# A change to a kernel

A Trainium2 kernel in Tile for eight cores. Each change is traced through the code before it is run; then its result is given, and at the end why.

## The inputs

From the reference program:

~~~python
D_MODEL = 1024
BATCH = 1
SEQ = 256
DEPTH = 2
N_META = 16
LEAD = 128
HG_WIDTH = 512
HG_HEADS = 4
HG_DK = 128
HG_DV = 128
HG_CHUNK = 64
DA_WIDTH = 512
DA_HEADS = 4
DA_DQK = 64
DA_DV = 128
Q_BLOCK = 128
REL_BUCKETS = 32
REL_MAX_DIST = 128
D_FF_DENSE = 2816
N_EXPERTS = 8
TOP_K = 2
D_FF_EXPERT = 3584
MOE_BLOCK = 128
EPS = 1e-6
NEG = -1e30
LB_MAX = 0.999
MIX_WIDTH = HG_WIDTH + DA_WIDTH
W_IN_COLS = 4 * HG_WIDTH + 2 * (DA_HEADS * 2 * DA_DQK) + DA_HEADS * DA_DV
N_DENSE = (DEPTH + 1) // 2
N_MOE = DEPTH // 2
kernel_name = 'hybrid_hgrn2_diffattn_moe'
_drawn_inputs = setup_float32
def setup_float32(seed: int = 0) -> dict:
    key = jax.random.key(0)
    ks = jax.random.split(key, 20)
    f32 = jnp.float32
    nrm = lambda k, shape, scale: jax.random.normal(k, shape, f32) * scale
    gain = lambda k, shape: 1.0 + 0.02 * jax.random.normal(k, shape, f32)
    return {
        'x': nrm(ks[0], (BATCH, SEQ, D_MODEL), 1.0),
        'meta': nrm(ks[1], (N_META, D_MODEL), 1.0),
        'rel_bias': nrm(ks[2], (REL_BUCKETS, DA_HEADS), 0.5),
        'norm_mix': gain(ks[3], (DEPTH, D_MODEL)),
        'w_in': nrm(ks[4], (DEPTH, D_MODEL, W_IN_COLS), D_MODEL ** -0.5),
        'hg_lb_logits': nrm(ks[5], (DEPTH, HG_WIDTH), 0.5),
        'hg_norm_w': gain(ks[6], (DEPTH, HG_DV)),
        'da_lambda': nrm(ks[7], (DEPTH, 4, DA_DQK), 0.1),
        'da_subln_w': gain(ks[8], (DEPTH, DA_DV)),
        'w_out': nrm(ks[9], (DEPTH, MIX_WIDTH, D_MODEL), MIX_WIDTH ** -0.5),
        'norm_ffn': gain(ks[10], (DEPTH, D_MODEL)),
        'dense_w1': nrm(ks[11], (N_DENSE, D_MODEL, D_FF_DENSE), D_MODEL ** -0.5),
        'dense_w3': nrm(ks[12], (N_DENSE, D_MODEL, D_FF_DENSE), D_MODEL ** -0.5),
        'dense_w2': nrm(ks[13], (N_DENSE, D_FF_DENSE, D_MODEL), D_FF_DENSE ** -0.5),
        'moe_router': nrm(ks[14], (N_MOE, D_MODEL, N_EXPERTS), D_MODEL ** -0.5),
        'moe_w1': nrm(ks[15], (N_MOE, N_EXPERTS, D_MODEL, D_FF_EXPERT), D_MODEL ** -0.5),
        'moe_w3': nrm(ks[16], (N_MOE, N_EXPERTS, D_MODEL, D_FF_EXPERT), D_MODEL ** -0.5),
        'moe_w2': nrm(ks[17], (N_MOE, N_EXPERTS, D_FF_EXPERT, D_MODEL), D_FF_EXPERT ** -0.5),
        'final_norm': gain(ks[18], (D_MODEL,)),
    }
def setup_float32(seed=0):
    import zlib
    import numpy as np
    out = dict(_drawn_inputs(seed))
    spreads = {}
    factors = {'hg_norm_w': 8.956,
     'final_norm': 24.375,
     'da_subln_w': 3.466,
     'hg_lb_logits': 3.027,
     'norm_ffn': 3.079}
    for name, (base, spread) in spreads.items():
        noise = np.random.default_rng([zlib.crc32(name.encode()), seed]).standard_normal(out[name].shape)
        drawn = base * np.exp(spread * noise) if base else spread * noise
        out[name] = jnp.asarray(drawn.astype(out[name].dtype))
    for name, factor in factors.items():
        out[name] = (out[name] * factor).astype(out[name].dtype)
    return out
def setup_inputs():
    return {k: jnp.asarray(v).astype(jnp.bfloat16) for k, v in setup_float32(0).items()}
~~~

## The kernel

This version passes the check below. Parts that the changes do not touch are left out, as marked.

~~~python
import math
import numpy as np
import concourse.bass as bass
from concourse import mybir
BF = mybir.dt.bfloat16
F16 = mybir.dt.float16
F32 = mybir.dt.float32
U32 = mybir.dt.uint32
U8 = mybir.dt.uint8
ACT = mybir.ActivationFunctionType
OP = mybir.AluOpType
AX = mybir.AxisListType
GROUPS = [list(range(8))]
ALL = ("core_a", "core_b", "hbm")
EPS = 1e-6
T = 272
W = 544
def input_shard_spec():
    return {
        "dense_w1": (None, None, ALL),
        "dense_w3": (None, None, ALL),
        "dense_w2": (None, ALL, None),
        "moe_w1": (None, ALL, None, None),
        "moe_w3": (None, ALL, None, None),
        "moe_w2": (None, ALL, None, None),
    }
def const_tables():
# ... lines 28 to 35 left out
    mk = np.tile(np.concatenate([m.astype(np.float64) for m in ms], axis=1), (4, 1))
# ... lines 37 to 39 left out
    S, X = i[:, None], i[None, :]
# ... lines 41 to 63 left out
def bc(ap, shape):
    return ap.to_broadcast(shape)
def kernel(tc, ins, outs):
# ... lines 67 to 71 left out
    gbase = pid * 128 + 1536 + (pid // 4) * 1024
    tabs = [nc.inline_tensor(a, name=f"tab{i}") for i, a in enumerate(const_tables())]
    ids = nc.inline_tensor(np.repeat(np.arange(8, dtype=np.float32)[:, None], 128, axis=1).copy(), name="etab")
    bias_scr = nc.dram_tensor("bias_scr", [1, W], BF)
    from contextlib import ExitStack
    es = ExitStack()
    per = es.enter_context(tc.sbuf_pool(name="per", bufs=1))
# ... lines 79 to 83 left out
    fr = fs.enter_context(tc.sbuf_pool(name="fr", bufs=1))
    def bank(dt=F32):
        if dt == F32:
            return pp.tile([128, 512], F32, name="b", tag="b")
        return pp.tile([128, 1024], dt, name="bh", tag="b")
    def mm(o, l, r, st=True, sp=True):
        return nc.tensor.matmul(o, lhsT=l, rhs=r, start=st, stop=sp)
    dma = nc.sync.dma_start
    gdma = nc.gpsimd.dma_start
    def table_set(name):
        nc.scalar.preload_act_table_set({"ln": "natural_log_exp_and_others", "tanh": "exp_and_others", "silu": "silu_and_others", "rsq": "abs_reciprocal_sqrt_and_small"}[name])
    table_set("ln")
    xt = fr.tile([128, 2, 1024], BF, name="xt", tag="s0")
    xm = fr.tile([128, 1024], BF, name="xm", tag="act")
    xo = fr.tile([34, 1024], BF, name="xo", tag="xo")
    idt = per.tile([128, 128], F16, name="idt")
    seg = fr.tile([128, 11, 128], F16, name="seg")
    segb = fr.tile([128, 11, 128], U8, name="segb", tag="tmp")
    aux = per.tile([128, 576], F16, name="aux")
    auxb = fr.tile([128, 576], U8, name="auxb", tag="un")
    oht = fr.tile([33, W], F16, name="oht")
    rows = fr.tile([32, 128], BF, name="rows")
    rows2 = fr.tile([6, 128], BF, name="rows2")
    relb = fr.tile([33, 4], BF, name="relb")
    lamt = fr.tile([1, 2, 4, 64], BF, name="lamt")
    nc.vector.memset(xm[0:112, :], 0.0)
    nc.vector.memset(relb[32:33, :], -1e30)
    dma(out=xm[112:128, :], in_=ins["meta"][:, :])
    dma(out=xt[:, 0, :], in_=ins["x"][0, 0:128, :])
    dma(out=xt[:, 1, :], in_=ins["x"][0, 128:256, :])
    dma(out=idt[:], in_=tabs[0][:, :])
    dma(out=segb[:], in_=tabs[1][:, :].rearrange("p (k t) -> p k t", t=128))
    gdma(out=rows[0:16, :], in_=ins["norm_mix"][:, :].rearrange("l (c p) -> (l c) p", p=128))
    gdma(out=rows[16:32, :], in_=ins["norm_ffn"][:, :].rearrange("l (c p) -> (l c) p", p=128))
    gdma(out=relb[0:32, :], in_=ins["rel_bias"][:, :])
    gdma(out=oht[:], in_=tabs[3][:, :])
    gdma(out=rows2[0:2, :], in_=ins["hg_norm_w"][:, :])
    gdma(out=rows2[2:4, :], in_=ins["da_subln_w"][:, :])
    ident_b = per.tile([128, 128], BF, name="ident_b")
    nc.gpsimd.tensor_copy(ident_b[:], idt[:])
    ident = idt[:]
    lmask = aux[:, 0:192]
# ... lines 126 to 128 left out
    def load_win(l, hooks):
        if l == 1:
            w = fr.tile([128, 8, 512], BF, name="win", tag="win")
            src = ins["w_in"][1].rearrange("(c p) f -> p c f", p=128)
            f_, q_, v_, g_ = [(w[:, :, 128 * k:128 * k + 128], src[:, :, bass.ds(gbase if k == 3 else wbase + 512 * k, 128)]) for k in (1, 0, 2, 3)]
            return w, (f_,), (q_, g_, v_)
        w = fr.tile([128, 8, 512], BF, name="win", tag="win")
        src = ins["w_in"][l].rearrange("(c p) f -> p c f", p=128)
        cols = lambda j: src[:, :, bass.ds(wbase + 512 * j, 128)]
        first = dma(out=w[:, :, 128:256], in_=cols(1))
        dma(out=rows2[4:6, :], in_=ins["hg_lb_logits"][:, bass.ds(head * 128, 128)])
        dma(out=w[:, :, 0:128], in_=cols(0))
        dma(out=w[:, :, 384:512], in_=src[:, :, bass.ds(gbase, 128)])
        hooks[0]()
        dma(out=w[:, :, 256:384], in_=cols(2))
        return w, first
    onet = per.tile([128, 1], BF, name="onet")
    nc.vector.memset(onet[:], 1.0 / 128)
    ones128 = onet[:, 0:1].to_broadcast([128, 128])
    epst = per.tile([128, 1], F32, name="epst")
    nc.vector.memset(epst[:], EPS)
    ss = fr.tile([128, 4], F32, name="ss")
    s3 = fr.tile([128, 3], F32, name="s3")
    nc.vector.memset(s3[:], 1.0)
    onek = per.tile([128, 1], BF, name="onek")
    nc.vector.memset(onek[:], 1.0 / 1024)
    ones1k = onek[:, 0:1].to_broadcast([128, 128])
    onesh = per.tile([128, 128], F16, name="onesh")
    nc.vector.memset(onesh[:], 1.0)
    wps = wp.tile([128, 512], F32, name="wps")
    def warm(n, w=512):
        for _ in range(n):
            mm(wps[:, 0:w], ones128, onet[:, 0:1].to_broadcast([128, w]))
    def rstd_from(dst, src, scale, tmp):
        nc.scalar.activation(tmp, src, ACT.Ln, bias=epst[0:dst.shape[0], :], scale=scale)
        nc.scalar.activation(dst, tmp, ACT.Exp, scale=-0.5)
    rb = fr.tile([33, 1], BF, name="rb")
    bsb = fr.tile([1, W], BF, name="bsb", tag="V")
    bps = [bank(), bank()]
    bias = [fr.tile([nq, nk], BF, name=f"bias{i}") for i, (nq, nk) in enumerate([(16, 16), (128, 144), (128, 272)])]
    junk = fr.tile([128, 1024], BF, name="junk", tag="s2")
    junk2 = fr.tile([128, 512], BF, name="junk2", tag="s1")
    nc.scalar.activation(junk[96:128, :], xm[96:128, :], ACT.Square, accum_out=s3[96:128, 2:3])
    for b in range(2):
        nc.scalar.activation(junk[:, 0:512], xt[:, b, 0:512], ACT.Square, accum_out=ss[:, 2 * b:2 * b + 1])
        nc.vector.scalar_tensor_tensor(out=junk2[:], in0=xt[:, b, 512:1024], scalar=1.0, in1=xt[:, b, 512:1024], op0=OP.mult, op1=OP.mult, accum_out=ss[:, 2 * b + 1:2 * b + 2])
    nc.vector.tensor_tensor(out=s3[:, 0:2], in0=ss[:, 0:4:2], in1=ss[:, 1:4:2], op=OP.add)
    nc.vector.tensor_copy(rb[:], relb[:, bass.ds(head, 1)])
    rs0 = fr.tile([128, 3], F32, name="rs0")
    lnt = fr.tile([128, 3], F32, name="lnt")
    vps = bank(BF)
    vec = per.tile([128, 38], F32, name="vec")
    def bias_out():
        warm(9)
        nc.tensor.transpose(vps[:, 0:32], rows[:], ident_b[0:32, 0:32])
        for hh in range(2):
            mm(bps[hh][0:1, 0:272], rb[:], oht[:, hh * 272:(hh + 1) * 272])
        rstd_from(rs0[:], s3[:], 1.0 / 1024, lnt[:])
        nc.scalar.activation(bsb[:, 0:272], bps[0][0:1, 0:272], ACT.Copy)
        nc.scalar.activation(bsb[:, 272:544], bps[1][0:1, 0:272], ACT.Copy)
        dma(out=bias_scr[:, :], in_=bsb[:])
    def bias_in():
        for t, q0 in ((bias[2], 144), (bias[1], 16), (bias[0], 0)):
            sap = bias_scr[:, :]
            dma(out=t[:], in_=bass.AP(tensor=sap.tensor, offset=272 - q0 - t.shape[0], ap=[[1, t.shape[0]], [1, t.shape[1]]]))
    win = [load_win(0, (bias_out, bias_in))[0], None]
    dma(out=auxb[:], in_=tabs[2][:, :])
    dma(out=xo[0:2, :], in_=ins["meta"][bass.ds(pid * 2, 2), :])
    dma(out=xo[2:34, :], in_=ins["x"][0, bass.ds(pid * 32, 32), :])
    bias_in()
    wout = [fr.tile([128, 1024], BF, name="wout0")]
    wobase = pid * 128
    dma(out=wout[0][:], in_=ins["w_out"][0, bass.ds(wobase, 128), :])
    d1 = fr.tile([128, 8, 352], BF, name="d1", tag="d1")
    d3 = fr.tile([128, 8, 352], BF, name="d3", tag="d3")
    d2 = fr.tile([128, 3, 1024], BF, name="d2")
    dma(out=d1[:], in_=ins["dense_w1"][0].rearrange("(c p) f -> p c f", p=128))
    dma(out=d3[:], in_=ins["dense_w3"][0].rearrange("(c p) f -> p c f", p=128))
    dma(out=d2[:, 0:2, :], in_=ins["dense_w2"][0, 0:256, :].rearrange("(c p) f -> p c f", p=128))
    dma(out=d2[0:96, 2, :], in_=ins["dense_w2"][0, 256:352, :])
    NG = 7
    w1g, w3g, w2g = [], [], []
    s1 = ins["moe_w1"][0, 0].rearrange("(c p) f -> p c f", p=128)
    s3 = ins["moe_w3"][0, 0].rearrange("(c p) f -> p c f", p=128)
    s2 = ins["moe_w2"][0, 0].rearrange("(c p) f -> p c f", p=128)
    chunks = []
    for g in range(NG):
        for lst, s_, nm_ in ((w1g, s1, "m1"), (w3g, s3, "m3")):
            t = w13.tile([128, 8, 512], BF, name=f"{nm_}_{g}")
# ... lines 218 to 221 left out
    tick = per.tile([128, 16], F32, name="tick")
    def hold(d):
        tc.add_manual_dep(d.ins, anchor[0].ins.name, mybir.DependencyInfo(mybir.DependencyClass.Sync, mybir.DependencyReason.DATA))
    def burst(n):
        for i in range(min(n, len(chunks))):
            o, src = chunks.pop(0)
            d = dma(out=o, in_=src)
            if i == 0 and anchor[0] is not None:
                hold(d)
    Qs = fr.tile([128, 10, T], F16, name="Qs")
    Ks = fr.tile([128, 9, T], F16, name="Ks")
    def rsqrt_to(dst, src):
        nc.scalar.activation(dst, src, ACT.Abs_reciprocal_sqrt, bias=epst[0:dst.shape[0], :])
    warm(3)
    dgx = fr.tile([128, 2, 128], F16, name="dgx", tag="sq2")
    dgm = fr.tile([128, 16], F16, name="dgm")
# ... lines 238 to 240 left out
    nc.vector.tensor_scalar(dgm[:], ident[:, 112:128], rs0[:, 2:3], None, OP.mult)
    gdma(out=lamt[:], in_=ins["da_lambda"][:, :, :].unsqueeze(0))
    nc.gpsimd.tensor_copy(seg[:], segb[:])
    SS = fr.tile([128, 2, 128], F16, name="SS")
    nc.gpsimd.memset(Ks[:, 2:6, :], 0.0)
    nc.gpsimd.memset(Qs[:, 1:6, :], 0.0)
    nc.gpsimd.memset(SS[:], 0.0)
    fnt = per.tile([128, 256], BF, name="fnt")
    fsrc = ins["final_norm"][:]
    gdma(out=fnt[:], in_=bass.AP(tensor=fsrc.tensor, offset=0, ap=[[256, 4], [0, 32], [1, 256]]))
    et = per.tile([128, 1], F32, name="et")
    gdma(out=et[:], in_=ids[bass.ds(pid, 1), :].rearrange("o p -> p o"))
    rt = per.tile([128, 8, 8], BF, name="rt")
    gdma(out=rt[:], in_=ins["moe_router"][0].rearrange("(c p) e -> p c e", p=128))
    nc.gpsimd.tensor_copy(aux[:], auxb[:])
    uT = fr.tile([128, 8, T], F16, name="uT", tag="uT")
    for c in range(8):
        ps = bank()
        cs = slice(c * 128, (c + 1) * 128)
        for b in range(2):
            mm(ps[:, 16 + 128 * b:144 + 128 * b], xt[:, b, cs], dgx[:, b, :])
        mm(ps[:, 0:16], xm[:, cs], dgm[:])
        if c % 2 == 0:
            nc.vector.tensor_scalar(uT[:, c, :], ps[:, 0:T], vec[:, c:c + 1], None, OP.mult)
        else:
            nc.scalar.activation(uT[:, c, :], ps[:, 0:T], ACT.Copy, scale=vec[:, c:c + 1])
    vps2 = bank(BF)
    nc.tensor.transpose(vps2[:, 0:6], rows2[:], ident_b[0:6, 0:6])
    nc.vector.tensor_copy(vec[:, 32:38], vps2[:, 0:6])
    lbd = fr.tile([128, 1], F32, name="lbd")
    lth = fr.tile([128, 1], F32, name="lth")
    lb = fr.tile([128, 2], F32, name="lb")
    lk = fr.tile([128, 2], F32, name="lk")
    lp = fr.tile([1, 2, 2, 64], F32, name="lp", tag="gc")
    ls = fr.tile([1, 2, 2], F32, name="ls")
    le = fr.tile([1, 2, 2], F32, name="le")
    nl1 = fr.tile([1, 2], F32, name="nl1")
    onef = fr.tile([1, 1], F32, name="onef")
    nlam = fr.tile([128, 2], F32, name="nlam")
    LI = [0.8 - 0.6 * math.exp(-0.3 * l) for l in range(2)]
    hgw = vec[:, 32:34]
    def gate_floor():
        nc.vector.tensor_tensor(out=lbd[:], in0=vec[:, 37:38], in1=vec[:, 36:37], op=OP.subtract)
        nc.vector.tensor_scalar(lbd[:], lbd[:], 80.0, -80.0, OP.min, OP.max)
        nc.scalar.activation(lth[:], lbd[:], ACT.Exp, scale=-1.0)
        nc.scalar.activation(lth[:], lth[:], ACT.Ln, bias=1.0)
        nc.vector.memset(lb[:], 0.0)
        nc.scalar.activation(lb[:, 1:2], lth[:], ACT.Exp, scale=-1.0)
        nc.vector.tensor_scalar(lb[:, 1:2], lb[:, 1:2], 0.999, 0.0, OP.min, OP.max)
        nc.scalar.activation(lk[:], lb[:], ACT.Ln, bias=1.0, scale=-1.0)
    def lambdas():
        nc.vector.tensor_tensor(out=lp[:], in0=lamt[:, :, 0:4:2, :], in1=lamt[:, :, 1:4:2, :], op=OP.mult)
        nc.vector.tensor_reduce(ls[:], lp[:], AX.X, OP.add)
        nc.scalar.activation(le[:], ls[:], ACT.Exp)
        nc.vector.memset(onef[:], 1.0)
        nc.vector.tensor_tensor(out=nl1[:], in0=le[:, :, 1], in1=le[:, :, 0], op=OP.subtract)
        for l in range(2):
            nc.vector.tensor_scalar(nl1[:, l:l + 1], nl1[:, l:l + 1], -LI[l], None, OP.add)
    def proj(ps, w, u, raw, c0=0, c1=8, xonly=True):
        for c in range(c0, c1):
            if raw is None:
                mm(ps[:, 0:T], w[:, c, :], u[:, c, :], c == 0, c == 7)
            elif xonly:
                mm(ps[:, 16:T].rearrange("p (r t) -> p r t", r=8), w[:, c, :], raw(c)[:, :, 2:34], c == 0, c == 7)
            else:
                mm(ps[:, 0:T].rearrange("p (r t) -> p r t", r=8), w[:, c, :], raw(c), c == 0, c == 7)
    def proj_v(ps, w, u, blocks=(0, 1, 2)):
        for i in blocks:
            t0, n = ((0, 16), (16, 128), (144, 128))[i]
            for c in range(8):
                mm(ps[0:n, i * 128:(i + 1) * 128], u[:, c, t0:t0 + n], w[:, c, :], c == 0, c == 7)
    def natural(dst, ps, l):
        if l == 0:
            return [(dst[:], ps[:, 0:T])]
        v = ps[:, 0:T].rearrange("p (r s) -> p r s", r=8)
        return [(dst[:, 16:T].rearrange("p (r t) -> p r t", r=8), v[:, :, 2:34]), (dst[:, 0:16].rearrange("p (r t) -> p r t", r=8), v[:, :, 0:2])]
    def mixer(l, w, u, oN, S, raw=None):
        q0 = 0 if l == 0 else 16
        V = fr.tile([128, 3, 128], F16, name="V", tag="V")
        ST = fr.tile([128, 3, 128], F16, name="ST", tag="ST")
        STm = fr.tile([16, T], F16, name="STm", tag="STm")
        gw = fr.tile([128, T], F32, name="gw", tag="gw")
        with tc.If(pid < 4) as cmp:
            psf, psq, psg, psv = bank(), bank(), bank(), bank()
            wf, wq = w[:, :, 128:256], w[:, :, 0:128]
            if l:
                proj(psf, wf, u, raw, 0, 4, False)
                proj(psq, wq, u, raw, 0, 2)
                proj(psf, wf, u, raw, 4, 8, False)
                proj(psq, wq, u, raw, 2, 8)
            else:
                proj(psf, wf, u, raw, 0, 8, False)
                proj(psq, wq, u, raw)
            proj(psg, w[:, :, 384:512], u, raw, 0, 8 if l else 4)
            f32t = lambda nm_: fr.tile([128, T], F32, name=nm_, tag=nm_)
            xc, e1, qc, gc = f32t("xc"), f32t("e1"), f32t("qc"), f32t("gc")
            nl = fr.tile([128, T], F16, name="nl", tag="nl")
            for o, s_ in natural(xc, psf, l):
                nc.vector.tensor_scalar(o, s_, 80.0, -80.0, OP.min, OP.max)
            nc.vector.tensor_scalar(qc[:, q0:], psq[:, q0:T], -80.0, None, OP.max)
            nc.scalar.activation(e1[:], xc[:], ACT.Exp, scale=-1.0)
            L = f32t("L")
            if l == 0:
                nc.scalar.activation(nl[:], e1[:], ACT.Ln, bias=1.0)
                nc.scalar.activation(L[:], e1[:], ACT.Ln, bias=1.0)
            else:
                nc.scalar.activation(L[:], e1[:], ACT.Ln, bias=1.0)
                nc.scalar.activation(e1[:], e1[:], ACT.Ln, bias=1.0, scale=lb[:, l:l + 1])
                nc.vector.tensor_tensor(out=nl[:], in0=L[:], in1=e1[:], op=OP.subtract)
            nc.vector.tensor_tensor(out=xc[:], in0=xc[:], in1=L[:], op=OP.add)
            if l:
                nc.vector.tensor_scalar(gc[:, q0:], psg[:, q0:T], -80.0, None, OP.max)
            pst = bank(F16)
            if l:
                proj_v(psv, w[:, :, 256:384], u, (1, 0))
            nc.tensor.transpose(pst[0:16, 0:128], nl[:, 0:16], ident)
            for b in range(2):
                nc.tensor.transpose(pst[:, 128 + 128 * b:256 + 128 * b], nl[:, 16 + 128 * b:144 + 128 * b], ident)
            if l == 0:
                proj(psg, w[:, :, 384:512], u, raw, 4, 8)
            else:
                proj_v(psv, w[:, :, 256:384], u, (2,))
            LF = fr.tile([128, 3, 128], F16, name="LF", tag="LF")
            nc.vector.tensor_copy(LF[:, 1:3, :], pst[:, 128:384].rearrange("p (b d) -> p b d", b=2))
            nc.vector.tensor_copy(LF[0:16, 0, :], pst[0:16, 0:128])
            if l == 0:
                nc.vector.tensor_scalar(gc[:, q0:], psg[:, q0:T], -80.0, None, OP.max)
            nc.scalar.activation(qc[:, q0:], qc[:, q0:], ACT.Exp, scale=-1.0)
            nc.scalar.activation(qc[:, q0:], qc[:, q0:], ACT.Ln, bias=1.0)
            nc.scalar.activation(qc[:, q0:], qc[:, q0:], ACT.Exp, scale=-1.0)
            nc.scalar.activation(Ks[:, 0, :], xc[:], ACT.Exp, scale=-1.0, bias=lk[:, 1:2] if l else 0.0)
            if l:
                nc.scalar.activation(gc[:, q0:], gc[:, q0:], ACT.Exp, scale=-1.0)
            nc.vector.tensor_tensor(out=Qs[:, 0, q0:], in0=qc[:, q0:], in1=psq[:, q0:T], op=OP.mult)
            if l:
                nc.vector.tensor_copy(V[:, 1:3, :], psv[:, 128:384].rearrange("p (b d) -> p b d", b=2))
                nc.vector.tensor_copy(V[0:16, 0, :], psv[0:16, 0:128])
            E = fr.tile([128, 9, T], F16, name="E", tag="s0")
            segf = seg[:].rearrange("p k t -> p (k t)")
            for lo in (0, 4):
                for b in range(2):
                    ps = bank()
                    if lo == 0:
                        mm(ps[:], LF[:, 1 + b, :], segf[:, 0:512])
                    elif b == 0:
# ... lines 386 to 388 left out
                        mm(ps[:, 384:512], LF[:, 2, :], seg[:, 8, :])
                    t0 = 16 + 128 * b
                    nc.scalar.activation(E[:, lo:lo + 4, t0:t0 + 128], ps[:].rearrange("p (k t) -> p k t", k=4), ACT.Exp, scale=-1.0)
                if lo == 0:
                    ps = bank()
                    mm(ps[:, 16:144], LF[:, 1, :], seg[:, 8, :])
                    mm(ps[:, 144:272], LF[:, 1, :], seg[:, 9, :], True, False)
                    mm(ps[:, 144:272], LF[:, 2, :], seg[:, 8, :], False, True)
                    mm(ps[:, 0:16], LF[0:16, 0, :], seg[0:16, 7, 0:16])
                    nm4 = 4 if l == 0 else 0
                    for k in range(nm4):
                        mm(ps[:, 272 + 16 * k:288 + 16 * k], LF[0:16, 0, :], seg[0:16, k, 0:16])
                    nc.scalar.activation(E[:, 8, :], ps[:, 0:T], ACT.Exp, scale=-1.0)
                    if nm4:
                        nc.scalar.activation(E[:, 0:4, 0:16], ps[:, 272:336].rearrange("p (k t) -> p k t", k=4), ACT.Exp, scale=-1.0)
            if l == 0:
                proj_v(psv, w[:, :, 256:384], u)
            else:
                warm(1)
            if l == 0:
                nc.scalar.activation(gc[:, q0:], gc[:, q0:], ACT.Exp, scale=-1.0)
            nc.scalar.activation(gc[:, q0:], gc[:, q0:], ACT.Ln, bias=1.0)
            nc.scalar.activation(gc[:, q0:], gc[:, q0:], ACT.Exp, scale=-1.0)
            def view(ap, lo, h):
                return ap[:, lo:T].rearrange("p (k two h) -> p k two h", two=2, h=h)
            def qprod(k, lo, m):
                nc.vector.tensor_tensor(out=view(Qs[:, k + 1, :], lo, m)[:, :, 1, :], in0=view(Qs[:, 0, :], lo, m)[:, :, 1, :], in1=view(E[:, k, :], lo, m)[:, :, 1, :], op=OP.mult)
            def kprod(k, lo, m, eng=nc.vector):
                eng.tensor_tensor(out=view(Ks[:, k + 1, :], lo, m)[:, :, 0, :], in0=view(Ks[:, 0, :], lo, m)[:, :, 0, :], in1=view(E[:, k, :], lo, m)[:, :, 0, :], op=OP.mult)
            for k in range(4):
                lo = 0 if l == 0 else 16
                qprod(k, lo, 1 << k)
                if k:
                    kprod(k, lo, 1 << k, nc.gpsimd)
            nc.vector.tensor_tensor(out=Qs[:, 9, 16:T], in0=Qs[:, 0, 16:T], in1=E[:, 8, 16:T], op=OP.mult)
            nc.vector.tensor_tensor(out=Ks[:, 1, 0:16], in0=Ks[:, 0, 0:16], in1=E[:, 8, 0:16], op=OP.mult)
            qprod(4, 16, 16)
            kprod(4, 16, 16)
            psd, pss, psx, psm = bank(), bank(), bank(), bank()
            dv = psd[:, 0:384].rearrange("p (b l t) -> p b l t", b=2, l=6)
            dm = psm[:, 0:80].rearrange("p (l t) -> p l t", l=5)
            for k, ls_ in [(0, (0, 2)), (2, (2, 3)), (3, (3, 4)), (4, (4, 5)), (5, (5, 6))]:
                if l == 0 and k < 5:
                    mm(dm[0:16, ls_[0]:ls_[1], :], Ks[:, k, 0:16], Qs[:, ls_[0]:ls_[1], 0:16])
                for b in range(2):
                    for j in range(4):
                        s0 = 16 + 128 * b + 32 * j
                        mm(dv[32 * j:32 * j + 32, b, ls_[0]:ls_[1], :], Ks[:, k, s0:s0 + 32], Qs[:, ls_[0]:ls_[1], s0:s0 + 32])
                if l and k == 3:
                    mm(psm[0:16, 128:384], Ks[:, 1, 0:16], Qs[:, 9, 16:T])
                if l and k < 4:
                    warm(1, 256)
            if l == 0:
                mm(psm[0:16, 128:384], Ks[:, 1, 0:16], Qs[:, 9, 16:T])
            kprod(6, 16, 64, nc.gpsimd)
            nc.gpsimd.tensor_tensor(out=Ks[:, 8, 16:144], in0=Ks[:, 0, 16:144], in1=E[:, 7, 16:144], op=OP.mult)
            qprod(5, 16, 32)
            kprod(5, 16, 32)
            qprod(6, 16, 64)
            nc.vector.tensor_tensor(out=Qs[:, 8, 144:T], in0=Qs[:, 0, 144:T], in1=E[:, 7, 144:T], op=OP.mult)
            if l == 0:
                nc.vector.tensor_copy(V[:, 1:3, :], psv[:, 128:384].rearrange("p (b d) -> p b d", b=2))
                nc.vector.tensor_copy(V[0:16, 0, :], psv[0:16, 0:128])
            tmp = fr.tile([128, 2, 192], F32, name="tmp", tag="tmp")
            nc.vector.tensor_tensor(out=tmp[:], in0=psd[:, 0:384].rearrange("p (b k) -> p b k", b=2), in1=bc(lmask.unsqueeze(1), [128, 2, 192]), op=OP.mult)
            for b in range(2):
                for i in range(2):
                    s0 = 16 + 128 * b + 64 * i
                    mm(pss[64 * i:64 * i + 32, b * 128 + 64 * i + 32:b * 128 + 64 * i + 64], Ks[:, 6, s0:s0 + 32], Qs[:, 6, s0 + 32:s0 + 64])
                s0 = 16 + 128 * b
                mm(pss[0:64, b * 128 + 64:b * 128 + 128], Ks[:, 7, s0:s0 + 64], Qs[:, 7, s0 + 64:s0 + 128])
            mm(psx[:, 0:128], Ks[:, 8, 16:144], Qs[:, 8, 144:272])
            warm(5 if l == 0 else 3)
            if l == 0:
                tmm = fr.tile([16, 5, 16], F32, name="tmm", tag="tmm")
                nc.vector.tensor_tensor(out=tmm[:], in0=dm[0:16], in1=lmask[0:16, :].rearrange("p (l t) -> p l t", l=6)[:, 0:5, 0:16], op=OP.mult)
            if l:
                nc.vector.tensor_copy(STm[:, 16:T], psm[0:16, 128:384])
            D = fr.tile([128, 2, 32], F16, name="D", tag="D")
            with nc.allow_low_precision("scores rounded to fp16"):
                nc.vector.tensor_reduce(D[:], tmp[:].rearrange("p b (l t) -> p b t l", l=6), AX.X, OP.add)
            table_set("rsq")
            pv = pss[:, 0:256].rearrange("p (b t) -> p b t", b=2)
            nc.scalar.activation(SS[0:64, :, 64:128], pv[0:64, :, 64:128], ACT.Copy)
            for i in range(2):
                nc.scalar.activation(SS[64 * i:64 * i + 32, :, 64 * i + 32:64 * i + 64], pv[64 * i:64 * i + 32, :, 64 * i + 32:64 * i + 64], ACT.Copy)
            nc.scalar.activation(ST[:, 1, :], psx[:, 0:128], ACT.Copy)
            if l == 0:
                nc.scalar.activation(STm[:, 16:T], psm[0:16, 128:384], ACT.Copy)
            nc.vector.tensor_tensor(
                out=ST[:, 0:3:2, :].rearrange("p b (g t) -> p b g t", g=4),
                in0=bc(D[:].unsqueeze(2), [128, 2, 4, 32]),
                in1=bc(bd.rearrange("p (g t) -> p g t", g=4).unsqueeze(1), [128, 2, 4, 32]),
                op=OP.mult)
            if l == 0:
                with nc.allow_low_precision("scores rounded to fp16"):
                    nc.vector.tensor_reduce(STm[:, 0:16], tmm[:].rearrange("p l t -> p t l"), AX.X, OP.add)
            nc.vector.scalar_tensor_tensor(out=gw[:, q0:], in0=psg[:, q0:T], scalar=hgw[:, l:l + 1], in1=gc[:, q0:], op0=OP.mult, op1=OP.mult)
        with cmp.Else():
            psk, psq, psa, psb, psc, pse, psv = [bank() for _ in range(7)]
            blocks = [(2, 144, 128, 272), (1, 16, 128, 144)] + ([(0, 0, 16, 16)] if l == 0 else [])
            place = {(2, 0): psa[:, 0:272], (2, 1): psb[:, 0:272], (1, 0): psc[:, 0:144], (1, 1): pse[:, 0:144], (0, 0): psc[0:16, 288:304], (0, 1): pse[0:16, 288:304]}
            for c in (0, 4) if l else (0,):
                proj(psk, w[:, :, 128:256], u, raw, c, c + 4 if l else 8, False)
                proj(psq, w[:, :, 0:128], u, raw, c, c + 4 if l else 8)
            if l:
                proj_v(psv, w[:, :, 384:512], u)
            qT = fr.tile([128, T], F16, name="qT", tag="nl")
            kT = fr.tile([128, T], F16, name="kT", tag="LF")
            for o, s_ in natural(kT, psk, l):
                nc.vector.tensor_copy(o, s_)
            nc.scalar.activation(qT[:, q0:], psq[:, q0:T], ACT.Copy, scale=0.125)
            nc.vector.memset(gw[:], 1.0)
            nc.vector.tensor_scalar(gw[:], gw[:], vec[:, 34 + l:35 + l], 1.0 - LI[l], OP.mult, OP.mult)
            if l == 0:
                lambdas()
            def keep_v():
                nc.scalar.activation(V[0:16, 0, :], psv[0:16, 0:128], ACT.Copy)
                nc.scalar.activation(V[:, 1:3, :], psv[:, 128:384].rearrange("p (b d) -> p b d", b=2), ACT.Copy)
            if l:
# ... lines 509 to 518 left out
            for i, t0, nq, nk in blocks:
                nm = fr.tile([nq, 2], F32, name=f"nm{i}", tag=f"nm{i}")
                sums = fr.tile([nq, 2], F32, name=f"sums{i}", tag=f"sums{i}")
                pr = fr.tile([nq, 2, nk], F16, name=f"pr{i}", tag={2: "L", 1: "xc", 0: "pr0"}[i])
# ... lines 523 to 532 left out
            for i, t0, nq, nk in blocks:
                pr, sums = prs[i]
                rl = fr.tile([nq, 2], F32, name=f"rl{i}", tag=f"rl{i}")
                dg = fr.tile([nq, 2, nq], F16, name=f"dg{i}", tag={2: "e1", 1: "qc", 0: "dg0"}[i])
# ... lines 537 to 567 left out
        sq = fr.tile([128, T], BF, name="sq", tag="sq")
# ... lines 569 to 573 left out
        rs = fr.tile([128, T], F32, name="rs", tag="e1")
        og = fr.tile([128, T], F32, name="og", tag="qc")
# ... lines 576 to 582 left out
    def follow(n):
        nt[0] += 1
        anchor[0] = nc.gpsimd.memset(tick[:, nt[0]:nt[0] + 1], 0.0)
        if callable(n):
            n()
        else:
            burst(n)
    def xchg(dst, src, pattern, **kw):
        nx[0] += 1
        with tc.collective(replica_groups=GROUPS, shared_outs=[dst], sems=1, stream=f"x{nx[0]}") as cc:
            (recv,) = cc.sems
            cc.remote_dma_broadcast_einops(dst, src, remote_sem=recv, sizes=kw.get("sizes"), **{pattern: kw["p"]})
            cc.wait_inc(recv, 16, acquire=[dst])
    def sum_send(chunks, S, resid, keep, u, wcol, rtag, n1, n2, post, w1=0, w2=0, tokmajor=False, split=False, gap=0, pre=None):
        n = 4 * S
        H = (slice(0, 4), slice(4, 8))
        snd = fr.tile([128, 2, 8, 4, S], F16, name="snd", tag="s3")
        rcv = fr.tile([128, 2, 8, n], F16, name="rcv", tag=rtag)
# ... lines 601 to 633 left out
        hv = [p[:, 0:n].rearrange("p (c s) -> p c s", c=4) for p in psh]
        sq = fr.tile([128, 8, S], BF, name="sq2", tag="sq2")
        hw = fr.tile([128, 8, S], F32, name="hw", tag="gc")
# ... lines 637 to 644 left out
        rs = fr.tile([128, S], F32, name="rs2", tag="rs2")
        rsqrt_to(rs[:], psn[:, 0:S])
        un = fr.tile([128, 2, n], F16, name="un", tag="un")
# ... lines 648 to 662 left out
    late = []
    def part1():
        win[1], now, rest = load_win(1, None)
        late.extend(rest)
        for i, (o, s_) in enumerate(now):
            d = dma(out=o, in_=s_)
            if i == 0:
                hold(d)
        anchor[0] = None
        burst(3)
    def part2():
        for i, (o, s_) in enumerate(late):
            d = dma(out=o, in_=s_)
            if i == 0:
                hold(d)
        wout.append(fr.tile([128, 1024], BF, name="wout1", tag="xo"))
        dma(out=wout[1][:], in_=ins["w_out"][1, bass.ds(wobase, 128), :])
        anchor[0] = None
        burst(10)
    def resid0(ps, h):
        for c in range(4):
            mm(ps[:, c * 34:(c + 1) * 34], xo[:, h * 512 + c * 128:h * 512 + (c + 1) * 128], ident_b[0:34, 0:34], c == 0, False)
    def split(nm_):
        hi = fr.tile([128, 8, 34], F16, name=nm_ + "hi")
        lo = fr.tile([128, 8, 34], F16, name=nm_ + "lo")
        def keep(hv, h, cs):
            nc.scalar.activation(hi[:, cs], hv, ACT.Copy)
            nc.vector.tensor_tensor(out=lo[:, cs], in0=hv, in1=hi[:, cs], op=OP.subtract)
        def resid(ps, h, s0=0):
            n = 4 * (34 - s0)
            mm(ps[:, 0:n], ident, hi[:, 4 * h:4 * h + 4, s0:34], True, False)
            mm(ps[:, 0:n], ident, lo[:, 4 * h:4 * h + 4, s0:34], False, False)
        return keep, resid
    burst(8)
    oN = fr.tile([128, 8 * 34], F16, name="oN", tag="oN")
    ev0 = fr.tile([128, 2, 8, T // 2], F16, name="ev0", tag="s2")
    keep0, resid1 = split("h0")
    sum_send(lambda c, ps: mm(ps, wout[0][:, c * 128:(c + 1) * 128], oN[:]), 34, resid0, keep0, ev0, 16, "s1", part1, part2, "silu", 5, 8, pre=lambda: mixer(0, win[0], uT, oN[:], 34))
    act = fr.tile([128, 3, T], F16, name="act", tag="act")
    FT = [(0, 128), (128, 128), (256, 96)]
    def col(ev, c):
        return ev[:, c // 4].rearrange("p r (c s) -> p c r s", c=4)[:, c % 4]
    for i, (f0, nf) in enumerate(FT):
        ps1, ps3 = bank(), bank()
        for h in range(2):
            for ps, d in ((ps1, d1), (ps3, d3)):
                for c in range(4 * h, 4 * h + 4):
                    mm(ps[0:nf, 0:T], d[:, c, f0:f0 + nf], col(ev0, c), c == 0, c == 7)
        sl = fr.tile([128, T], F32, name="sl", tag="L")
        nc.scalar.activation(sl[0:nf, :], ps1[0:nf, 0:T], ACT.Silu)
        nc.vector.tensor_tensor(out=act[0:nf, i, :], in0=sl[0:nf, :], in1=ps3[0:nf, 0:T], op=OP.mult)
    def w2mm(c, ps, part=None):
        for i, (f0, nf) in enumerate(FT):
            if part is not None and (i == 2) != part:
                continue
            mm(ps, d2[0:nf, i, c * 128:(c + 1) * 128], act[0:nf, i, :], i == 0, i == 2)
    ev1 = fr.tile([128, 2, 8, T // 2], F16, name="ev1", tag="d1")
    keep1, resid2 = split("h1")
    sum_send(w2mm, 34, resid1, keep1, ev1, 8, "s1", 7, 36, "ln", 5, 8, split=True, gap=2)
    uT1 = fr.tile([128, 8, T], F16, name="uT", tag="uT")
    for c2 in range(4):
        cs = slice(c2 * 2, c2 * 2 + 2)
        dst = uT1[:, cs, 16:T].rearrange("p c (r t) -> p c r t", r=8)
        e4 = ev1[:, c2 // 2].rearrange("p r (c s) -> p c r s", c=4)
        src = e4[:, 2 * (c2 % 2):2 * (c2 % 2) + 2, :, 2:34]
# ... lines 728 to 733 left out
    oN1 = fr.tile([128, 256], F16, name="oN1", tag="oN")
    htok = fr.tile([32, 1024], F32, name="htok", tag="s1")
    res = per.tile([128, 256], F32, name="res")
    ident_f = fr.tile([128, 128], F32, name="ident_f", tag="xc")
    G2 = per.tile([128, 4, 32], F32, name="G2")
    G1 = fr.tile([128, 32], F32, name="G1", tag="L")
    def keep2(hv, h, cs):
        nc.vector.tensor_copy(h2[:, cs].rearrange("p c (j t) -> p c t j", j=2), hv.rearrange("p c (t j) -> p c t j", j=2))
        if h == 0:
# ... lines 743 to 753 left out
    ev2 = per.tile([128, 2, 8, 128], F16, name="ev2")
    h2 = fr.tile([128, 8, 32], F32, name="h2", tag="qc")
# ... lines 756 to 758 left out
    PARTS = [(0, 4), (4, 2), (6, 2)]
    for c0, n in PARTS:
        w2g.append([])
        for g in range(NG):
            t = mo.tile([128, 4, n * 128], BF, name=f"m2_{c0}_{g}")
# ... lines 764 to 774 left out
    utok = mo.tile([128, 2, 1024], F16, name="utok", tag="utok")
    mx = mo.tile([128, 2, 8], F32, name="mx")
    mi = mo.tile([128, 2, 8], U32, name="mi")
# ... lines 778 to 781 left out
    eqh = mo.tile([128, 2, 2], F16, name="eqh")
    nc.vector.tensor_scalar(eqh[:], mi[:, :, 0:2], et[:, 0:1], None, OP.is_equal)
    ch = mo.tile([128, 2], F32, name="ch")
    nc.vector.tensor_tensor(out=ch[:], in0=eqh[:, :, 0], in1=eqh[:, :, 1], op=OP.add)
    for j, hh in ((0, 0), (0, 1), (1, 1), (1, 0)):
        ps = bank(F16)
# ... lines 788 to 802 left out
    P = mo.tile([128, 2, 128], F16, name="P", tag="P")
    for j in range(2):
        nc.vector.tensor_scalar(P[:, j, :], iota, psp[:, j:j + 1], ch[:, j:j + 1], OP.is_equal, OP.mult)
    cnt = mo.tile([128, 1], U32, name="cnt")
    nc.vector.tensor_copy(cnt[:], psp[:, 4:5])
    xe = mo.tile([128, 8, 128], F16, name="xe")
    def gather():
        for hh in range(4):
            ps = bank()
            for c2 in range(2):
                c = hh * 2 + c2
                for j in range(2):
                    mm(ps[:, c2 * 128:(c2 + 1) * 128], utok[:, j, c * 128:(c + 1) * 128], P[:, j, :], j == 0, j == 1)
            src = ps[:, 0:256].rearrange("p (c s) -> p c s", c=2)
            if hh % 2 == 0:
                nc.vector.tensor_copy(xe[:, hh * 2:hh * 2 + 2, :], src)
            else:
                nc.scalar.activation(xe[:, hh * 2:hh * 2 + 2, :], src, ACT.Copy)
    gather()
    pos = mo.tile([128, 2], F32, name="pos")
    nc.vector.tensor_copy(pos[:], psp[:, 0:2])
    creg = nc.values_load(cnt[0:1, 0:1], min_val=0, max_val=256, skip_runtime_bounds_check_because="a count of 256 tokens")
    dl = mo.tile([128, 2], F32, name="dl")
    nc.vector.tensor_tensor(out=dl[:], in0=mx[:, :, 1], in1=mx[:, :, 0], op=OP.subtract)
    th = mo.tile([128, 2], F32, name="th")
    nc.scalar.activation(th[:], dl[:], ACT.Tanh, scale=0.5)
    de = mo.tile([128, 2], F32, name="de")
    nc.vector.tensor_tensor(out=de[:], in0=eqh[:, :, 1], in1=eqh[:, :, 0], op=OP.subtract)
    nc.vector.tensor_tensor(out=de[:], in0=de[:], in1=th[:], op=OP.mult)
    gate = mo.tile([128, 2], F32, name="gate")
    nc.vector.tensor_tensor(out=gate[:], in0=de[:], in1=ch[:], op=OP.add)
    nc.vector.tensor_scalar(gate[:], gate[:], 0.5, None, OP.mult)
    G = mo.tile([128, 2, 128], F16, name="G")
    GT = mo.tile([128, 2, 128], F16, name="GT")
    def scatter_table(io):
        for j in range(2):
            nc.vector.tensor_scalar(G[:, j, :], io, pos[:, j:j + 1], gate[:, j:j + 1], OP.is_equal, OP.mult)
    def scatter_flip():
        ps = bank(F16)
        for j in range(2):
            nc.tensor.transpose(ps[:, j * 128:(j + 1) * 128], G[:, j, :], ident)
        nc.vector.tensor_copy(GT[:], ps[:, 0:256].rearrange("p (j t) -> p j t", j=2))
    scatter_table(iota)
    ae = mo.tile([128, 28, 128], F16, name="ae", tag="ae")
    ysn = mo.tile([128, 8, 256], F16, name="ysn")
    yt = ysn[:].rearrange("p (j m) f -> p j (m f)", j=2)
    yy = mo.tile([128, 2, 1024], F16, name="yy")
    def send(q):
        cc7.remote_dma_broadcast_einops(yrc[32 * q:32 * q + 32, :, :], yt[:, :, 256 * q:256 * q + 256], remote_sem=cc7.sems[0], rearrange="R (S t) j f -> S (j t) R f", sizes={"t": 16})
    def expert(N, first, final=True):
        for g in range(NG):
# ... lines 854 to 858 left out
            sl = mo.tile([128, 512], F32, name="sle", tag="sle")
# ... lines 860 to 868 left out
        def turn(k):
            c0, n = PARTS[k]
            ps = bank(F16)
            for c in range(n):
                nc.tensor.transpose(ps[0:N, c * 128:(c + 1) * 128], yT[:, c0 + c, :], ident)
            nc.vector.tensor_copy(y[0:N, c0 * 128:(c0 + n) * 128], ps[0:N, 0:n * 128])
# ... lines 875 to 910 left out
    def experts():
        with tc.If(creg < 97) as c96:
            expert(96, True)
        with c96.Else():
            with tc.If(creg < 113) as c112:
                expert(112, True)
            with c112.Else():
                with tc.If(creg < 129) as c128:
                    expert(128, True)
                with c128.Else():
                    expert(128, True, False)
                    io2 = mo.tile([128, 128], F16, name="io2")
# ... lines 923 to 928 left out
    yrc = mo.tile([128, 8, 256], F16, name="yrc")
# ... lines 930 to 935 left out
    h = mo.tile([128, 256], F32, name="h")
# ... lines 937 to 940 left out
    fj = mo.tile([128, 256], BF, name="fj", tag="P")
    fss = mo.tile([128, 1], F32, name="fss")
    hf = mo.tile([128, 256], F32, name="hf", tag="sle")
# ... lines 944 to 947 left out
    frs = mo.tile([128, 1], F32, name="frs")
    rsqrt_to(frs[:], psn[:, 0:1])
    fo = mo.tile([128, 256], BF, name="fo")
    nc.vector.tensor_scalar(fo[:], hf[:], frs[:, 0:1], None, OP.mult)
    fg = mo.tile([128, 2, 4, 256], BF, name="fg", tag="ae")
# ... lines 953 to 962 left out
~~~

## The check

Each version is built for the chip and then run in the instruction-level simulator with its race detector on. The run must end, and the outputs must be finite and agree with the reference within bounds. A version can fail by a data race, a semaphore race, a deadlock, NaN or inf, wrong values, a read of memory that it has not written, or a refusal by the build. The simulator fills memory that was never written with NaN and refuses most reads of bytes that still belong to an earlier tile. Tile gives a tile its slot at its first write; tiles of one tag take their slots in the order in which the code first writes them, while other ready work may be reordered; a deadlock over slots is found when the kernel is built.

## Change 1, to the kernel above

~~~diff
--- before.py
+++ after.py
@@ -138,9 +138,11 @@
         first = dma(out=w[:, :, 128:256], in_=cols(1))
         dma(out=rows2[4:6, :], in_=ins["hg_lb_logits"][:, bass.ds(head * 128, 128)])
         dma(out=w[:, :, 0:128], in_=cols(0))
-        dma(out=w[:, :, 384:512], in_=src[:, :, bass.ds(gbase, 128)])
+        dma(out=w[:, 0:4, 384:512], in_=src[:, 0:4, bass.ds(gbase, 128)])
         hooks[0]()
+        dma(out=w[:, 4:8, 384:512], in_=src[:, 4:8, bass.ds(gbase, 128)])
         dma(out=w[:, :, 256:384], in_=cols(2))
+        hooks[1]()
         return w, first
     onet = per.tile([128, 1], BF, name="onet")
     nc.vector.memset(onet[:], 1.0 / 128)
@@ -154,6 +156,8 @@
     nc.vector.memset(onek[:], 1.0 / 1024)
     ones1k = onek[:, 0:1].to_broadcast([128, 128])
     onesh = per.tile([128, 128], F16, name="onesh")
+    oneg = per.tile([128, 1], F32, name="oneg")
+    nc.gpsimd.memset(oneg[:], 1.0)
     nc.vector.memset(onesh[:], 1.0)
     wps = wp.tile([128, 512], F32, name="wps")
     def warm(n, w=512):
@@ -195,7 +199,6 @@
     dma(out=auxb[:], in_=tabs[2][:, :])
     dma(out=xo[0:2, :], in_=ins["meta"][bass.ds(pid * 2, 2), :])
     dma(out=xo[2:34, :], in_=ins["x"][0, bass.ds(pid * 32, 32), :])
-    bias_in()
     wout = [fr.tile([128, 1024], BF, name="wout0")]
     wobase = pid * 128
     dma(out=wout[0][:], in_=ins["w_out"][0, bass.ds(wobase, 128), :])
@@ -331,7 +334,8 @@
             else:
                 proj(psf, wf, u, raw, 0, 8, False)
                 proj(psq, wq, u, raw)
-            proj(psg, w[:, :, 384:512], u, raw, 0, 8 if l else 4)
+            if l:
+                proj(psg, w[:, :, 384:512], u, raw)
             f32t = lambda nm_: fr.tile([128, T], F32, name=nm_, tag=nm_)
             xc, e1, qc, gc = f32t("xc"), f32t("e1"), f32t("qc"), f32t("gc")
             nl = fr.tile([128, T], F16, name="nl", tag="nl")
@@ -357,21 +361,25 @@
             for b in range(2):
                 nc.tensor.transpose(pst[:, 128 + 128 * b:256 + 128 * b], nl[:, 16 + 128 * b:144 + 128 * b], ident)
             if l == 0:
-                proj(psg, w[:, :, 384:512], u, raw, 4, 8)
+                proj(psg, w[:, :, 384:512], u, raw, 0, 4)
             else:
                 proj_v(psv, w[:, :, 256:384], u, (2,))
             LF = fr.tile([128, 3, 128], F16, name="LF", tag="LF")
             nc.vector.tensor_copy(LF[:, 1:3, :], pst[:, 128:384].rearrange("p (b d) -> p b d", b=2))
             nc.vector.tensor_copy(LF[0:16, 0, :], pst[0:16, 0:128])
-            if l == 0:
-                nc.vector.tensor_scalar(gc[:, q0:], psg[:, q0:T], -80.0, None, OP.max)
+            def sig3():
+                nc.scalar.activation(qc[:, q0:], qc[:, q0:], ACT.Exp, scale=-1.0)
+            def ks0():
+                nc.scalar.activation(Ks[:, 0, :], xc[:], ACT.Exp, scale=-1.0, bias=lk[:, 1:2] if l else 0.0)
             nc.scalar.activation(qc[:, q0:], qc[:, q0:], ACT.Exp, scale=-1.0)
+            if l == 0:
+                ks0()
             nc.scalar.activation(qc[:, q0:], qc[:, q0:], ACT.Ln, bias=1.0)
-            nc.scalar.activation(qc[:, q0:], qc[:, q0:], ACT.Exp, scale=-1.0)
-            nc.scalar.activation(Ks[:, 0, :], xc[:], ACT.Exp, scale=-1.0, bias=lk[:, 1:2] if l else 0.0)
             if l:
+                sig3()
+                ks0()
                 nc.scalar.activation(gc[:, q0:], gc[:, q0:], ACT.Exp, scale=-1.0)
-            nc.vector.tensor_tensor(out=Qs[:, 0, q0:], in0=qc[:, q0:], in1=psq[:, q0:T], op=OP.mult)
+                nc.vector.tensor_tensor(out=Qs[:, 0, q0:], in0=qc[:, q0:], in1=psq[:, q0:T], op=OP.mult)
             if l:
                 nc.vector.tensor_copy(V[:, 1:3, :], psv[:, 128:384].rearrange("p (b d) -> p b d", b=2))
                 nc.vector.tensor_copy(V[0:16, 0, :], psv[0:16, 0:128])
@@ -389,6 +397,9 @@
                         mm(ps[:, 384:512], LF[:, 2, :], seg[:, 8, :])
                     t0 = 16 + 128 * b
                     nc.scalar.activation(E[:, lo:lo + 4, t0:t0 + 128], ps[:].rearrange("p (k t) -> p k t", k=4), ACT.Exp, scale=-1.0)
+                    if l == 0 and lo == 0 and b == 0:
+                        sig3()
+                        nc.vector.tensor_tensor(out=Qs[:, 0, q0:], in0=qc[:, q0:], in1=psq[:, q0:T], op=OP.mult)
                 if lo == 0:
                     ps = bank()
                     mm(ps[:, 16:144], LF[:, 1, :], seg[:, 8, :])
@@ -398,17 +409,17 @@
                     nm4 = 4 if l == 0 else 0
                     for k in range(nm4):
                         mm(ps[:, 272 + 16 * k:288 + 16 * k], LF[0:16, 0, :], seg[0:16, k, 0:16])
+                    if nm4:
+                        proj(psg, w[:, :, 384:512], u, raw, 4, 8)
+                        nc.vector.tensor_scalar(gc[:, q0:], psg[:, q0:T], -80.0, None, OP.max)
+                        nc.scalar.activation(E[:, 0:4, 0:16], ps[:, 272:336].rearrange("p (k t) -> p k t", k=4), ACT.Exp, scale=-1.0)
                     nc.scalar.activation(E[:, 8, :], ps[:, 0:T], ACT.Exp, scale=-1.0)
-                    if nm4:
-                        nc.scalar.activation(E[:, 0:4, 0:16], ps[:, 272:336].rearrange("p (k t) -> p k t", k=4), ACT.Exp, scale=-1.0)
             if l == 0:
                 proj_v(psv, w[:, :, 256:384], u)
             else:
                 warm(1)
             if l == 0:
                 nc.scalar.activation(gc[:, q0:], gc[:, q0:], ACT.Exp, scale=-1.0)
-            nc.scalar.activation(gc[:, q0:], gc[:, q0:], ACT.Ln, bias=1.0)
-            nc.scalar.activation(gc[:, q0:], gc[:, q0:], ACT.Exp, scale=-1.0)
             def view(ap, lo, h):
                 return ap[:, lo:T].rearrange("p (k two h) -> p k two h", two=2, h=h)
             def qprod(k, lo, m):
@@ -442,6 +453,8 @@
                 mm(psm[0:16, 128:384], Ks[:, 1, 0:16], Qs[:, 9, 16:T])
             kprod(6, 16, 64, nc.gpsimd)
             nc.gpsimd.tensor_tensor(out=Ks[:, 8, 16:144], in0=Ks[:, 0, 16:144], in1=E[:, 7, 16:144], op=OP.mult)
+            nc.gpsimd.tensor_scalar(gc[:, q0:], gc[:, q0:], 1.0, None, OP.add)
+            nc.gpsimd.tensor_tensor(out=gc[:, q0:], in0=oneg[:, 0:1].to_broadcast([128, T - q0]), in1=gc[:, q0:], op=OP.divide)
             qprod(5, 16, 32)
             kprod(5, 16, 32)
             qprod(6, 16, 64)
~~~

### Trace

1. The hunks, in the diff's order.
   - `load_win`, layer 0: the gate columns `w[:, :, 384:512]` load in two halves, chunks 0:4 and 4:8, around `hooks[0]()`. `hooks[1]()` is called at the end.
   - New `per` tile `oneg` [128,1] F32, filled by a Pool memset.
   - The direct `bias_in()` after the `xo` loads is removed.
   - `mixer`: the early gate projection now runs for l=1 only.
   - l=0: chunks 0..3 of the gate projection run after the `nl` transposes. The `gc` clamp leaves that place. `sig3` and `ks0` wrap two activations. For l=0 `ks0` moves up, while `sig3` and the `Qs[:, 0]` product move into the E loop.
   - l=0: chunks 4..7 of the gate projection and the `gc` clamp move behind the `E[:, 8]` matmuls. The two E activations swap.
   - The `gc` Ln and Exp pair goes. Pool add and divide on `gc` come after the `Ks[:, 8]` product.

2. Names and hooks. Is `hooks[1]` defined and called once? The call is `load_win(0, (bias_out, bias_in))`, so index 1 is `bias_in`, defined with `bias` and `bias_scr` before that line. `load_win(1, None)` returns inside `if l == 1:` before either hook. The removed call was the only other one printed, so the bias tiles are still loaded once.

3. DRAM order of the bias. `bias_out` ends with `dma(out=bias_scr[:, :], in_=bsb[:])`, and `bias_in` reads the same tensor through `bass.AP(tensor=sap.tensor, ...)`. Two weight DMAs (chunks 4:8 of the gate, then the V columns) now separate them, where the V, `auxb` and two `xo` DMAs did before. Does queue order have to carry this? The Trainium skill says that two DMAs of one queue are not ordered without a completion wait. Tile records read-after-write on the tensor that an access names and emits the semaphore wait, so distance on the queue plays no part. Offsets: for (144,128) the start is 0 and the last index 127+271=398; for (16,128) the start is 128 and the last 128+127+143=398; for (0,16) the start is 256 and the last 286. All lie below 544.

4. Can the earlier wait on the sync queue close a cycle? `auxb`, `xo` and `wout` now stand behind the bias reads. `bias_out` needs `rows`, `rb`, `oht`, `s3`, `epst`, `ident_b` and three banks. These come from DMAs of `meta`, `x` and `idt` earlier on the sync queue, Pool-queue DMAs and local work. None needs `auxb`, `xo` or `wout`. The cost is delay only.

5. Coverage of `w`. Chunks 0:4 and 4:8 of columns 384:512 make all eight chunks, from the same `gbase`. With 0:128, 128:256 and 256:384 the 512 columns are complete before `proj` or `proj_v` reads them. The Else branch reads `w[:, :, 384:512]` through the same tracked tile.

6. Gate accumulation for l=0. `raw` is None, so each matmul is `mm(ps[:, 0:T], w[:, c, :], u[:, c, :], c == 0, c == 7)`. First trip c=0 has start; c=3 ends the first call without stop. The second call takes c=4 to c=7 with stop at 7. Between them PE writes the banks of E matmuls 0, 1 and the `E[:, 8]` group. Does another start clear `psg`'s bits? A start clears one bank on its quadrants, and two live tiles never share a bank. `psg` is live until `gw`, so chunk 4 adds onto chunk 3's sum. For l=1 the default c0=0, c1=8 equals the former call.

7. Bank slots for l=0. The count for `pp` is in lines left out; the Else branch holds seven named banks (`psk` to `psv`), and `wps` is one of the eight in PSUM. With seven, first writes now run psf, psq, pst, psg, A (lo=0, b=0), B, C (`E[:, 8]`), which fills seven. The eighth, D (lo=4, b=0), needs a release.
   - `psf` is released by the `xc` clamp, which ran long before `pst` was filled.
   - The ninth takes `pst`, released by the two `LF` copies.
   - `psv` takes A after its Exp; `psm`, `psd`, `pss` and `psx` follow as B, C, D, the ninth tile and `psq` drain.
   
   Does the later `psq` release hang? It needs `sig3` and the product, which need A's Exp only in program order. PE reaches A without any slot of `psq`. The clamp of `psg` on Vector waits for chunks 4..7, which stand after C, and C's slot is already open. No backward arrow appears.

8. Activation order. For l=0 `qc` gets Exp, then Ln, then `sig3` Exp(-1), with `ks0` between the first two. `ks0` reads `xc`, already `xc + L`, and writes `Ks[:, 0]`; it shares no bytes with `qc`. For l=1 the order is Exp, Ln, `sig3`, `ks0`, Exp of `gc`, product, as before. `Qs[:, 0]` is written under `lo == 0 and b == 0`, met exactly once, and `qprod(0, ...)` comes after both `lo` trips. The product reads PSUM `psq` and SBUF `qc`, one PSUM input.

9. The swapped E activations read disjoint columns: 272:336 into `E[:, 0:4, 0:16]` and 0:272 into `E[:, 8]`. All four nm4 matmuls precede both. The swap is harmless.

10. The gate chain. For l=0: clamp of `psg`, Exp after the loop, Pool add 1, Pool divide, `gw`. For l=1 the clamp and Exp sit earlier, and Ln and Exp are gone for both. Each layer applies Exp once. Largest exponent 80: exp is about 5.5e34, plus 1 is finite in fp32, and its reciprocal about 1.8e-35 is still a normal number. Where exp underflows to 0 the answer is 1. So the value is 1/(1+e^-g), what exp(-ln(1+e^-g)) gave.

11. Legality of the Pool operands. `gc` is an SBUF F32 tile and `oneg` is in SBUF, so Pool touches no PSUM. `oneg[:, 0:1].to_broadcast([128, T - q0])` is 272 wide for l=0 and 256 for l=1, matching `gc[:, q0:]`; the same broadcast form serves `ones128`. `out` equals `in1` element for element, and each Q7 core keeps its own 16 partitions, so add then divide stays within a core; Tile also orders them. Whether the builder takes `OP.divide` on this engine the Trainium skill does not say; this remains a small open risk. `oneg` is written by its memset before any read and adds four bytes of data per partition before padding.

12. Cross-engine edges of `gc`: clamp on Vector to Exp on ACT, Exp on ACT to Pool, Pool to Vector in `scalar_tensor_tensor` for `gw`. The code order has both Pool lines before `gw`, so Tile waits on the divide. `gc`'s tag is later taken by `hw`, whose first write must wait for `gw`'s read.

13. Weighing. Nothing found fails on every schedule. The riskiest new access is the split `psg` group kept open across other banks' matmuls; the line `c == 0, c == 7` together with its own live bank closes it. Next is the Pool divide, where only builder acceptance is unconfirmed. The forecast is a pass, with a small remainder on refusal.

Verdict before the run: it passes the check (chance of passing: 88 in 100).

### Result

The version was refused by the build.

~~~text
AssertionError: tensor_tensor on nc.gpsimd: divide with in0 dt.float32, in1 dt.float32 and out dt.float32 has no Pool-engine datapath: with a floating-point out the Pool engine runs only pow, or add, subtract and mult on floating-point inputs (neuron-cc: NCC_IBIR766 "the Pool engine only supports pow/add/subtract/mult for float TensorTensor", or NCC_IXCG966 / NCC_IXCG083 when in0 is a 32- or 64-bit integer); use nc.vector.tensor_tensor
~~~

## Why change 1 failed

Another version passed the same check. Against the failing version (the hunks that bear on the fault; 9 others are left out):

~~~diff
--- before.py
+++ after.py
@@ -156,8 +154,6 @@
     nc.vector.memset(onek[:], 1.0 / 1024)
     ones1k = onek[:, 0:1].to_broadcast([128, 128])
     onesh = per.tile([128, 128], F16, name="onesh")
-    oneg = per.tile([128, 1], F32, name="oneg")
-    nc.gpsimd.memset(oneg[:], 1.0)
     nc.vector.memset(onesh[:], 1.0)
     wps = wp.tile([128, 512], F32, name="wps")
     def warm(n, w=512):
@@ -415,11 +419,13 @@
                         nc.scalar.activation(E[:, 0:4, 0:16], ps[:, 272:336].rearrange("p (k t) -> p k t", k=4), ACT.Exp, scale=-1.0)
                     nc.scalar.activation(E[:, 8, :], ps[:, 0:T], ACT.Exp, scale=-1.0)
             if l == 0:
-                proj_v(psv, w[:, :, 256:384], u)
+                proj_v(psv, w[:, :, 256:384], u, (1,))
             else:
                 warm(1)
             if l == 0:
                 nc.scalar.activation(gc[:, q0:], gc[:, q0:], ACT.Exp, scale=-1.0)
+            nc.scalar.activation(gc[:, q0:], gc[:, q0:], ACT.Ln, bias=1.0)
+            nc.scalar.activation(gc[:, q0:], gc[:, q0:], ACT.Exp, scale=-1.0)
             def view(ap, lo, h):
                 return ap[:, lo:T].rearrange("p (k two h) -> p k two h", two=2, h=h)
             def qprod(k, lo, m):
@@ -453,15 +461,10 @@
                 mm(psm[0:16, 128:384], Ks[:, 1, 0:16], Qs[:, 9, 16:T])
             kprod(6, 16, 64, nc.gpsimd)
             nc.gpsimd.tensor_tensor(out=Ks[:, 8, 16:144], in0=Ks[:, 0, 16:144], in1=E[:, 7, 16:144], op=OP.mult)
-            nc.gpsimd.tensor_scalar(gc[:, q0:], gc[:, q0:], 1.0, None, OP.add)
-            nc.gpsimd.tensor_tensor(out=gc[:, q0:], in0=oneg[:, 0:1].to_broadcast([128, T - q0]), in1=gc[:, q0:], op=OP.divide)
             qprod(5, 16, 32)
             kprod(5, 16, 32)
             qprod(6, 16, 64)
             nc.vector.tensor_tensor(out=Qs[:, 8, 144:T], in0=Qs[:, 0, 144:T], in1=E[:, 7, 144:T], op=OP.mult)
-            if l == 0:
-                nc.vector.tensor_copy(V[:, 1:3, :], psv[:, 128:384].rearrange("p (b d) -> p b d", b=2))
-                nc.vector.tensor_copy(V[0:16, 0, :], psv[0:16, 0:128])
             tmp = fr.tile([128, 2, 192], F32, name="tmp", tag="tmp")
             nc.vector.tensor_tensor(out=tmp[:], in0=psd[:, 0:384].rearrange("p (b k) -> p b k", b=2), in1=bc(lmask.unsqueeze(1), [128, 2, 192]), op=OP.mult)
             for b in range(2):
~~~

The added pair on `nc.gpsimd` replaces ScalarE's Ln and Exp on `gc`. Its second line is `nc.gpsimd.tensor_tensor(out=gc[:, q0:], in0=oneg[:, 0:1].to_broadcast([128, T - q0]), in1=gc[:, q0:], op=OP.divide)`. Both `oneg` and `gc` are created as F32, so the three dtypes are float32, as the message prints.

The rule that decides the case comes from the message: with a floating-point output, a Pool `tensor_tensor` runs only pow, or add, subtract and mult on floating-point inputs. Divide is outside that list, so the builder's assertion fires as the line is traced. Shapes, order and values play no part. `mixer(0, ...)` is traced first, with `q0` 0 and an operand 272 wide; that the refusal came in this call is likely, since the message does not name the layer. The `tensor_scalar` with `OP.add` just before it is not what the message names.

The repair deletes both Pool lines and `oneg`, whose only reader was the divide. It restores `ACT.Ln` with `bias=1.0` and `ACT.Exp` with `scale=-1.0` on `gc`. This is a cure: the refused instruction is gone and the same value, 1/(1+e^-g), is formed on ScalarE. The two restored lines stand in the passing kernel as well.

On a chip. The build refuses this version, so no program exists and nothing reaches a chip.

The trace in hindsight. Step 11 reached the deciding line and went wrong there. It wrote "Whether the builder takes `OP.divide` on this engine the Trainium skill does not say; this remains a small open risk", and step 13 then ranked the split `psg` group as riskier. That the risk was small was assumed.

The printed code gave a warning: the Pool `tensor_tensor` calls it shows, through `kprod` and the `Ks[:, 8]` product, all use `OP.mult`, and no printed line of the kernel before the change divides on any engine. The exact list of permitted operations stands in the message.

Step 11 also leaned on `ones128` for the broadcast. That operand feeds a TensorE matmul and shows nothing about Pool. The message does not object to the broadcast.

Step 7 states one schedule of bank slots without the pool's size, which is not printed, so its closing sentence is stronger than its evidence. The offsets in step 3 and the range in step 10 recount correctly.

To carry over. When a change moves arithmetic to `nc.gpsimd`, check the operation itself against what that engine's instruction supports, besides memory and dtype: a float32 Pool `tensor_tensor` accepts add, subtract, mult and pow, and the build refuses divide.
